# A change to a kernel

A Trainium2 kernel in Tile for eight cores. Each change is traced through the code before it is run; then its result is given, and at the end why.

## The inputs

From the reference program:

~~~python
D_MODEL = 1024
BATCH = 1
SEQ = 512
DEPTH = 2
N_HEADS = 8
Q_LORA = 256
KV_LORA = 128
QK_NOPE = 64
QK_ROPE = 32
QK_DIM = QK_NOPE + QK_ROPE
V_DIM = 64
ATTN_WIDTH = N_HEADS * V_DIM
ROPE_THETA = 10000.0
Q_BLOCK = 128
D_SSM = 512
GROUP_CH = 16
N_GROUPS = D_SSM // GROUP_CH
STATE = 64
DT_MIN = 0.001
DT_MAX = 0.1
D_FF = ((8 * D_MODEL + 3 * 256 - 1) // (3 * 256)) * 256
IN_COLS = Q_LORA + KV_LORA + QK_ROPE + D_SSM + 2 * D_MODEL
EPS = 1e-6
kernel_name = "mla_s5_gated_hybrid_encoder"
~~~

The reference program's inputs, by name, type and shape, before any split over the cores:

~~~text
x: bfloat16 [1, 512, 1024]
norm1_g: bfloat16 [2, 1024]
w_in: bfloat16 [2, 1024, 2976]
q_lat_g: bfloat16 [2, 256]
w_uq: bfloat16 [2, 256, 768]
kv_lat_g: bfloat16 [2, 128]
w_uk: bfloat16 [2, 128, 512]
w_uv: bfloat16 [2, 128, 512]
q_norm_g: bfloat16 [2, 96]
k_norm_g: bfloat16 [2, 96]
w_attn_up: bfloat16 [2, 512, 1024]
ssm_lam_re: bfloat16 [2, 2, 32, 64]
ssm_lam_im: bfloat16 [2, 2, 32, 64]
ssm_log_dt: bfloat16 [2, 2, 32]
ssm_b_re: bfloat16 [2, 2, 32, 64, 16]
ssm_b_im: bfloat16 [2, 2, 32, 64, 16]
ssm_c_re: bfloat16 [2, 2, 32, 16, 64]
ssm_c_im: bfloat16 [2, 2, 32, 16, 64]
ssm_d: bfloat16 [2, 512]
w_glu: bfloat16 [2, 512, 2048]
w_o: bfloat16 [2, 1024, 1024]
norm2_g: bfloat16 [2, 1024]
w_ffn_gate: bfloat16 [2, 1024, 2816]
w_ffn_up: bfloat16 [2, 1024, 2816]
w_ffn_down: bfloat16 [2, 2816, 1024]
~~~

## The kernel

This version passes the check below. Parts that the changes do not touch are left out, as marked.

~~~python
import math
from contextlib import ExitStack
import ml_dtypes
import numpy as np
import concourse.bass as bass
from concourse import mybir
ALU = mybir.AluOpType
AF = mybir.ActivationFunctionType
AX = mybir.AxisListType
BF = mybir.dt.bfloat16
F32 = mybir.dt.float32
FH = mybir.dt.float16
# ... lines 13 to 15 left out
NL = 2
SEQ = 512
FF = 352
FT = (128, 128, 96)
# ... lines 20 to 36 left out
def _consts():
# ... lines 38 to 54 left out
    ch = 8.0 * np.arange(64)
    kv = np.concatenate([np.arange(9), ch, np.arange(9)[::-1], ch]).astype(np.float32)
# ... lines 57 to 60 left out
    cf = np.concatenate([pair, np.tile(kv, (128, 1)), sg, 2 * math.pi * (1 - 1e-6) * sg[:, 1:2]], 1).astype(np.float32)
# ... lines 62 to 66 left out
    return ident, cb, cf, rope
def kernel(tc, ins, outs):
    nc = tc.nc
    V, S, T, D = nc.vector, nc.scalar, nc.tensor, nc.sync
# ... lines 71 to 82 left out
    P = InOrder()
# ... lines 84 to 89 left out
    with ExitStack() as es:
# ... lines 91 to 93 left out
        wk = es.enter_context(tc.sbuf_pool(name="wk", bufs=1))
        ps = es.enter_context(tc.psum_pool(name="ps", bufs=3))
        def mm(nm):
            return ps.tile([128, 512], F32, name=nm, tag="mm", bufs=3)
        def sm(nm, shape=(128, 512), dt=F32):
            return ps.tile(list(shape), dt, name=nm, tag="sm", bufs=3)
        def bb(nm, shape=(128, 512), dt=F32):
            return ps.tile(list(shape), dt, name=nm, tag="bb", bufs=2)
# ... lines 102 to 116 left out
        for ch in range(2):
            D.dma_start(out=xb[ch * 64:ch * 64 + 64, :], in_=ins["x"][0][:, ch * 512:ch * 512 + 512])
        cf = cp.tile([128, cf_np.shape[1]], F32, name="cf")
        S.dma_start(out=cf[:], in_=cf_d[:])
# ... lines 121 to 124 left out
        P.dma_start(out=ldt[:], in_=ins["ssm_log_dt"][:, :, :].rearrange("l d g -> (l d g)").partition_broadcast(128))
# ... lines 126 to 135 left out
        pair = cf[:, 0:128]
        kv = [cf[:, 128:201], cf[:, 201:274]]
        sgn = cf[:, 274:275]
        sgn2 = cf[:, 275:276]
        s2pi = cf[:, 276:277]
        glat = cp.tile([128, NL, 256], BF, name="glat")
        qkg = cp.tile([128, NL, 2, 96], BF, name="qkg")
        ropet = cp.tile([128, 64], F32, name="ropet")
        gx = wk.tile([128, 512], BF, name="gx", tag="a1")
        g2 = wk.tile([2, 2, NL, 512], BF, name="g2", tag="ya")
        gT = cp.tile([128, 2, NL, 8], F32, name="gT")
        wlat, wug, wuq, wuk, wuv, wau, wgl, wo, wfu, wfd = ({} for _ in range(10))
        def wsl(l):
            return ins["w_in"][l].rearrange("(k p) c -> p k c", p=128)
        def load_lat(l, h):
            if h == 0:
                wlat[l] = wp.tile([128, 8, 416], BF, name=f"wlat{l}", tag="wlat")
            return [D.dma_start(out=wlat[l][:, h * 4:h * 4 + 4, :], in_=wsl(l)[:, h * 4:h * 4 + 4, 0:416])]
# ... lines 154 to 160 left out
        def load_u(l):
            t = wug[l] = wp.tile([128, 8, 320], BF, name=f"wug{l}", tag="wug")
            return [D.dma_start(out=t[:, :, 0:64], in_=wsl(l)[:, :, bass.ds(pid * 64 + 416, 64)])]
# ... lines 164 to 167 left out
        def load_br(l):
# ... lines 169 to 172 left out
            t = wau[l] = wp.tile([128, 4, 128], BF, name=f"wau{l}", tag="wau")
            return r + [D.dma_start(out=t[:], in_=ins["w_attn_up"][l].rearrange("(p j) c -> p j c", j=4))]
        def load_o(l):
            t = wo[l] = wp.tile([128, 8, 1024], BF, name=f"wo{l}", tag="wo")
            wsrc = ins["w_o"][l].rearrange("(k p) c -> p k c", p=128)
            return [D.dma_start(out=t[:, h * 2:h * 2 + 2], in_=wsrc[:, h * 2:h * 2 + 2]) for h in range(4)]
        def load_f(l):
            t = wfu[l] = wp.tile([128, 8, 2, FF], BF, name=f"wfu{l}", tag="wfu")
            r = []
            for h in range(2):
                for z, nm in enumerate(("w_ffn_gate", "w_ffn_up")):
                    wsrc = ins[nm][l].rearrange("(k p) c -> p k c", p=128)
                    for ch in range(2):
                        k0 = ch * 4 + h * 2
# ... lines 187 to 191 left out
        def load_gx():
            for ch in range(2):
                D.dma_start(out=gx[ch * 64:ch * 64 + 64, :], in_=ins["norm1_g"][0:1, ch * 512:ch * 512 + 512].partition_broadcast(64))
        def load_g2():
            for n, nm in enumerate(("norm1_g", "norm2_g")):
                D.dma_start(out=g2[:, n], in_=ins[nm][:, :].rearrange("l (c f) -> c l f", c=2))
        def behind(dmas, mm_):
            for d in dmas:
                tc.add_manual_dep(d.ins, mm_.ins.name,
                                  mybir.DependencyInfo(mybir.DependencyClass.Sync, mybir.DependencyReason.DATA))
        load_gx()
        load_lat(0, 0)
        pid = D.partition_id()
        load_lat(0, 1)
# ... lines 206 to 211 stand in the diff
            D.dma_start(out=cin[:, :, z, :], in_=ins[nm][:, :, :, :, :].rearrange("l d g c p -> (g c) (l d) p"))
        D.dma_start(out=ropet[:], in_=rope_d[bass.ds(pid * 128, 128), :])
# ... lines 214 to 220 stand in the diff
        cg = cp.tile([128, NL, 2, 32], F32, name="cg")
        sgt = cp.tile([128, NL, 2, 32], F32, name="sgt")
        def rope_tables(l, E):
            for z in range(2):
                E.tensor_tensor(cg[:, l, z, :], ropet[:, 0:32], qkg[:, l, z, 64:96], op=ALU.mult)
                E.tensor_tensor(sgt[:, l, z, 0:16], ropet[:, 32:48], qkg[:, l, z, 80:96], op=ALU.mult)
                E.tensor_tensor(sgt[:, l, z, 16:32], ropet[:, 48:64], qkg[:, l, z, 64:80], op=ALU.mult)
        st = {}
        bpad = cp.tile([128, 8, 240], FH, name="bpad")
        V.memset(bpad[:], 0.0)
        lam = cp.tile([128, 2, 16], F32, name="lam")
        dt = cp.tile([128, 16], F32, name="dt")
        are = cp.tile([128, 16], F32, name="are")
# ... lines 234 to 238 left out
        def tab_lam():
            plam = bb("plam", (128, 2, 16), BF)
# ... lines 241 to 253 left out
        def tab_small(l):
# ... lines 255 to 260 left out
            V.tensor_scalar(r9[:], t9[:], MAGIC, MAGIC, op0=ALU.add, op1=ALU.subtract)
            V.tensor_tensor(t9[:], t9[:], r9[:], op=ALU.subtract)
            sin9 = st["sin9"] = cp.tile([128, 8, 9], F32, name=f"sin9{l}", tag="sin9")
            S.activation(r9[:], t9[:], AF.Sin, scale=math.pi)
            S.activation(sin9[:], t9[:], AF.Sin, scale=2 * math.pi * (1 - 1e-6))
# ... lines 266 to 281 left out
        def tab_rnd(l, E):
            turn, rnd = st["turn"], st["rnd"]
            E.tensor_scalar(rnd[:], turn[:], MAGIC, MAGIC, op0=ALU.add, op1=ALU.subtract)
            E.tensor_tensor(turn[:], turn[:], rnd[:], op=ALU.subtract)
        def tab_sin(l):
            turn, rnd = st["turn"], st["rnd"]
            sinR = st["sinR"] = cp.tile([128, 8, 64], FH, name=f"sinR{l}", tag="sinR")
            S.activation(rnd[:], turn[:], AF.Sin, scale=math.pi)
            S.activation(sinR[:], turn[:], AF.Sin, scale=s2pi)
            S.activation(rnd[:], rnd[:], AF.Square)
        def tab_cos(l):
            mag = st["mag"]
            cos9 = st["cos9"] = cp.tile([128, 8, 9], F32, name=f"cos9{l}", tag="cos9")
            V.tensor_scalar(cos9[:], st["r9"][:], -2.0, 1.0, op0=ALU.mult, op1=ALU.add)
# ... lines 296 to 299 left out
        def tab_rot(l):
            cosR = st["cosR"] = cp.tile([128, 8, 64], FH, name=f"cosR{l}", tag="cosR")
            if l == 0:
                S.activation(cosR[:], st["rnd"][:], AF.Copy, scale=-2.0, bias=1.0)
            else:
                P.tensor_scalar(cosR[:], st["rnd"][:], -2.0, 1.0, op0=ALU.mult, op1=ALU.add)
        def tab_den(l):
# ... lines 307 to 311 left out
            V.tensor_tensor(den[:], den[:], dn2[:], op=ALU.add)
            V.reciprocal(den[:], den[:])
        def tab_b(l, E, mid=None):
# ... lines 315 to 330 left out
            E.tensor_tensor(cre[:], cre[:], tq[:], op=ALU.add)
# ... lines 332 to 337 left out
        def tab_bb(l):
# ... lines 339 to 349 left out
            V.tensor_tensor(bb1[:], bb1[:], tb[:], op=ALU.add)
# ... lines 351 to 353 left out
        def tab_in(z):
            if z == 0:
                st["pb"] = bb("pb", (128, 2, 16, 16), BF)
# ... lines 357 to 366 left out
        def tab_c0():
            pc = st["pc"] = bb("pc", (128, 2, 4, 64), BF)
# ... lines 369 to 371 left out
        def tab_c1(nms):
            pc = st["pc"]
            for nm, z, sc in (("c1", 0, sgn2), ("c2", 1, -1.0), ("c1s", 0, -1.0), ("c2s", 1, sgn)):
                if nm in nms:
                    t = st[nm] = cp.tile([128, 16, 16], BF, name=nm)
                    S.activation(t[:].rearrange(fl), pc[:, z].rearrange(fl), AF.Copy, scale=sc)
        def tab_d():
            pcd = bb("pcd", (128, 8), BF)
            T.transpose(pcd[:], din[:].rearrange(fl), ident[0:8, 0:8])
            st["pcd"] = pcd
        S1, TG, GA, GB = {}, {}, {}, {}
        dgc = cp.tile([128, 8, 128], BF, name="dgc")
        def tab_dg(l):
            for g in range(4):
                if l == 0:
                    S.activation(dgc[:, g, :], ident, AF.Copy, scale=dcol[:, g:g + 1])
                else:
                    P.tensor_scalar_mul(dgc[:, l * 4 + g, :], ident, dcol[:, l * 4 + g:l * 4 + g + 1])
        def tab_wb(l, z, E, ds=range(2)):
# ... lines 391 to 396 left out
            for d in ds:
                ks = slice(7, None, -1) if d == 0 else slice(8, 0, -1)
                E.tensor_tensor(t[:, d * 4:d * 4 + 4], pw_[:, d * 4:d * 4 + 4, ks].unsqueeze(3).to_broadcast(s4),
                                bb_[:, :, d * 4:d * 4 + 4].rearrange("p c a -> p a c").unsqueeze(2).to_broadcast(s4), op=ALU.mult)
        def tab_wsum(l, E):
            E.tensor_tensor(st["wb"][:], st["wt0"][:], st["wt1"][:], op=ALU.add)
        def tab_s1(l):
            wb = st["wb"]
            s1 = S1[l] = cp.tile([128, 8, 128], FH, name=f"s1_{l}", tag="s1_")
            pS = bb(f"pS{l}", (128, 8, 128), FH)
            for dg in range(8):
                T.transpose(pS[:, dg, :], wb[:, dg].rearrange(fl), identh[:])
            st["pS"] = pS
        def tab_s1c(l):
            S.copy(S1[l][:], st["pS"][:])
        GSP = {"a": ("c1", "c2", ALU.add, GA), "b": ("c2s", "c1s")}
        def tab_gm(l, nm, z, E):
            t = st[f"g{nm}{z}"] = cp.tile(sh9, FH, name=f"gt{z}{nm}_{l}", tag=f"gt{z}{nm}")
            c = st[GSP[nm][z]]
            GB[(l, nm, z)] = t
            r = []
            for ds in (slice(0, 4), slice(4, 8)) if E is P else (slice(0, 8),):
                sh = [128, ds.stop - ds.start, 9, 16]
                r.append(E.tensor_tensor(t[:, ds], (st["pr"], st["pi"])[z][:, ds].unsqueeze(3).to_broadcast(sh),
                                         c[:, l * 8 + ds.start:l * 8 + ds.stop].unsqueeze(2).to_broadcast(sh), op=ALU.mult))
            return r
        def tab_ga(l, nm, E):
            _, _, op, dst = GSP[nm]
            t = dst[l] = cp.tile(sh9, FH, name=f"g{nm}{l}", tag=f"g{nm}")
            E.tensor_tensor(t[:], st[f"g{nm}0"][:], st[f"g{nm}1"][:], op=op)
# ... lines 427 to 433 stand in the diff
                for ti in range(8):
                    bpf = bpad[:, g, (7 - ti) * 16:(7 - ti) * 16 + 128]
                    bpb = bpad[:, 4 + g, (7 - ti) * 16:(7 - ti) * 16 + 128]
                    T.matmul(pT[:, o + ti * 16:o + 128], lhsT=bpf, rhs=ga[:, g, 0:8 - ti, :].rearrange(fl), start=(ti == 0), stop=False)
                    if ti == 0:
                        T.matmul(pT[:, o:o + 128], lhsT=ident, rhs=dgc[:, l * 4 + g, :], start=False, stop=False)
                    T.matmul(pT[:, o:o + (ti + 1) * 16], lhsT=bpb, rhs=ga[:, 4 + g, 8 - ti:9, :].rearrange(fl), start=False, stop=(ti == 7))
        def tab_tg(l):
            tg = TG[l] = cp.tile([128, 4, 128], FH, name=f"tg{l}", tag="tg")
            S.copy(tg[:].rearrange(fl), st["pT"][:])
        def split(src, nm, tag, shape, eng=None):
            hi = wk.tile(shape, FH, name=f"{nm}hi", tag=f"{tag}hi")
# ... lines 446 to 453 left out
        def warm(n):
# ... lines 455 to 457 left out
            dm = mm(f"warm{nwarm[0]}")
            for _ in range(n):
                T.matmul(dm[:], lhsT=xb[:, 0:128], rhs=xb[:], start=True, stop=True)
        def spare(pt_, n):
            for _ in range(n):
                T.matmul(pt_[:, 256:512], lhsT=xb[:, 0:128], rhs=xb[:, 0:256], start=True, stop=True)
        def fill(w):
            w() if callable(w) else warm(w)
        def norm(xr, n, l, nm, prec, w=(0, 0)):
# ... lines 467 to 470 left out
            pss = sm(f"pss{nm}")
            T.matmul(pss[:, 0:1], lhsT=pair, rhs=ss[:], start=True, stop=True)
            ms = wk.tile([128, 1], F32, name=f"ms{nm}", tag="ms")
            V.tensor_scalar(ms[:], pss[:, 0:1], 1.0 / 1024, EPS, op0=ALU.mult, op1=ALU.add)
# ... lines 475 to 479 left out
            if prec:
                V.tensor_copy(identh[:], ident)
                x32 = wk.tile([128, 512], F32, name=f"x32{nm}", tag="zs")
# ... lines 483 to 485 left out
            def tr(z, src, h):
                hs = slice(h * 256, h * 256 + 256)
                ov = owns[z][:].rearrange("p k r -> p (k r)")
                pt = sm(f"pt{nm}{z}{h}", (128, 256), FH)
                for b in range(2):
                    T.transpose(pt[:, b * 128:b * 128 + 128], src[:, h * 256 + b * 128:h * 256 + b * 128 + 128], identh[:])
                V.tensor_copy(ov[:, hs], pt[:])
                return ov[:, hs]
# ... lines 494 to 514 left out
        class Deferred:
            def __init__(self, n, l, nm, rs, s_prev, base):
# ... lines 517 to 524 left out
                self.hs = wk.tile([128, 1], F32, name=f"hs{nm}", tag="dhs", bufs=2)
                P.tensor_scalar_mul(self.hs[:], self.s[:], 0.5)
                self.bs = base
            def base(self):
                self.x = wk.tile([128, 512], F32, name=f"xs{self.nm}", tag="xsc")
                S.activation(self.x[:], self.bs[:], AF.Copy, scale=self.s[:])
            def add(self, p0, p1, cs, src):
                V.scalar_tensor_tensor(self.x[p0:p1, cs], src, self.hs[p0:p1], self.x[p0:p1, cs], op0=ALU.mult, op1=ALU.add)
# ... lines 533 to 536 left out
            def half(self, h):
                ks = slice(h * 4, h * 4 + 4)
                pt = ps.tile([128, 4, 64], F32, name=f"pt{self.nm}{h}", tag="mm", bufs=3)
                for b in range(2):
                    T.transpose(pt[:, b * 2:b * 2 + 2].rearrange("p a b -> p (a b)"),
                                self.x[:, h * 256 + b * 128:h * 256 + b * 128 + 128], identf[:])
                V.tensor_tensor(self.own[:, ks], pt[:], gT[:, self.n, self.l, ks].unsqueeze(2).to_broadcast([128, 4, 64]), op=ALU.mult)
            def send(self, h):
                ov = self.own[:].rearrange("p k r -> p (k r)")
                bcast(self.allx[h][:], ov[:, h * 256:h * 256 + 256], "R p f -> S p R f", False, f"x{h}")
# ... lines 547 to 551 left out
            def rms(self):
                nm = self.nm
                pss = sm(f"pss{nm}")
                for h in range(2):
                    m_ = T.matmul(pss[:, 0:1], lhsT=pair, rhs=self.ss[:, h:h + 1], start=(h == 0), stop=(h == 1))
                ms = wk.tile([128, 1], F32, name=f"ms{nm}", tag="ms")
                V.tensor_scalar(ms[:], pss[:, 0:1], 1.0 / 1024, self.es[:], op0=ALU.mult, op1=ALU.add)
                rs = self.rs = wk.tile([128, 1], F32, name=f"rs{nm}", tag="rs")
                P.tensor_tensor(rs[:], ms[:], mhalf[:, 0:1], op=ALU.pow)
                return m_
            def factor(self):
                nm = self.nm
                dg = wk.tile([64, 64], F32, name=f"dg{nm}", tag="dgf")
                V.tensor_scalar_mul(dg[:], identf[0:64, 0:64], self.rs[0:64])
                pc_ = self.pc = sm(f"pcr{nm}")
                T.matmul(pc_[:, 0:64], lhsT=ones[:], rhs=dg[:], start=True, stop=True)
# ... lines 568 to 571 left out
            def factor_send(self):
# ... lines 573 to 575 left out
                self.cf = self.c[:].rearrange("p r f -> p (r f)")
# ... lines 577 to 581 left out
        KORD = [(b * 2 + ch, ch * 4 + b) for b in range(4) for ch in range(2)]
        W = {"n1": (6, 6), "n2": (7, 7), "lat1": 3, "wo": 9, "ffn": 12}
# ... lines 584 to 589 left out
        for l in range(NL):
# ... lines 591 to 593 left out
            else:
                owns, allx = [nd.own], nd.allx
            pl = (mm if l else sm)(f"pl{l}")
            no = len(owns)
            def lat_mm(z, ks, first, last):
                own = owns[z]
                for i, (kx, kw) in enumerate(ks):
                    st_, sp_ = first and i == 0, last and i == len(ks) - 1
                    T.matmul(pl[0:64, 0:256], lhsT=own[:, kx, :], rhs=wlat[l][:, kw, 0:256], start=st_, stop=sp_)
                    m_ = T.matmul(pl[64:128, 0:160], lhsT=own[:, kx, :], rhs=wlat[l][:, kw, 256:416], start=st_, stop=sp_)
                return m_
            if l == 0:
# ... lines 606 to 613 left out
                nf = Deferred(1, 0, "f0", rs1, None, xr)
                nf.base()
# ... lines 616 to 619 left out
            else:
                nd.rms()
                mlat = lat_mm(0, KORD, True, True)
                nd.factor()
            t_br = load_br(l)
            pu = (mm if l else bb)(f"pu{l}")
            def u_mm(i0, i1):
                for i, (kx, kw) in list(enumerate(KORD))[i0:i1]:
                    m_ = T.matmul(pu[0:64, :], lhsT=wug[l][:, kw, 0:64], rhs=xk(allx, kx), start=(i == 0), stop=(i == 7))
                return m_
            tgate, pgts = {}, {}
            def gate(z, i0=0, i1=8):
                if i0 == 0:
                    pgts[z] = (mm, sm)[z](f"pgt{l}{z}")
# ... lines 634 to 647 stand in the diff
            lscr = wk.tile([128, 256], BF, name=f"lscr{l}", tag="lscr")
            lss = wk.tile([128, 2], F32, name=f"lss{l}", tag="lss")
            krp = wk.tile([128, 32], F32, name=f"krp{l}", tag="krp")
            krs = wk.tile([128, 1], F32, name=f"krs{l}", tag="krs")
            lms = wk.tile([128, 2], F32, name=f"lms{l}", tag="lms")
            le = wk.tile([128, 2], F32, name=f"le{l}", tag="le")
            lrs = wk.tile([128, 2], F32, name=f"lrs{l}", tag="lrs")
            if l:
                rsx = wk.tile([128, 1], F32, name="rsx", tag="rsx")
                P.tensor_tensor(rsx[:], nd.rs[:], nd.rs[:], op=ALU.mult)
            krr = wk.tile([128, 32], F32, name=f"krr{l}", tag="krr")
            lat32 = wk.tile([128, 256], F32 if prec else FH, name=f"lat32{l}", tag="y2" if prec else "lath")
            if prec:
                V.memset(lat32[64:128, 128:256], 0.0)
            for rows, cols, n in ((slice(0, 64), slice(0, 256), 256), (slice(64, 128), slice(0, 128), 128)):
                if l == 0:
                    V.tensor_tensor(lat32[rows, 0:n], pl[rows, cols], glat[rows, l, 0:n], op=ALU.mult)
                else:
                    V.scalar_tensor_tensor(lat32[rows, 0:n], pl[rows, cols], nd.rs[rows], glat[rows, l, 0:n], op0=ALU.mult, op1=ALU.mult)
            for rows in (slice(0, 64), slice(64, 128)):
                V.tensor_copy(krr[rows], pl[64:128, 128:160])
            lparts = split(lat32[:], f"lat{l}", "lat", [128, 256], V) if prec else [lat32]
            S.activation(lscr[64:128, 0:128], pl[64:128, 0:128], AF.Square, scale=128 ** -0.5, accum_out=lss[64:128, 1:2])
            S.activation(lscr[0:64], pl[0:64, 0:256], AF.Square, scale=1.0 / 16, accum_out=lss[0:64, 0:1])
            P.tensor_copy(lss[0:64, 1:2], lss[64:128, 1:2])
            P.tensor_copy(lss[64:128, 0:1], lss[0:64, 0:1])
            def lat_rs():
                if l == 0:
                    P.tensor_scalar_add(lms[:], lss[:], EPS)
                else:
                    P.tensor_scalar(lms[:], lss[:], rsx[:], EPS, op0=ALU.mult, op1=ALU.add)
                P.tensor_tensor(lrs[:], lms[:, 1:2].to_broadcast([128, 2]), ph[:], op=ALU.pow)
                P.tensor_tensor(le[:], lms[:], e96[:], op=ALU.mult)
            if l:
                nd.factor_row()
                nd.factor_send()
# ... lines 684 to 686 left out
            for z, lp in enumerate(lparts):
                plt = sm(f"plt{l}{z}", (128, 2, 64), FH)
                plt2 = ps.tile([128, 64], FH, name=f"plu{l}{z}", tag="mm", bufs=3)
# ... lines 690 to 699 left out
            else:
                P.tensor_scalar(krp[:], krr[:], nd.rs[:], lrs[:, 0:1], op0=ALU.mult, op1=ALU.mult)
                for h in range(2):
                    hs = slice(h * 256, h * 256 + 256)
                    V.scalar_tensor_tensor(xr[:, hs], dsums[h][:, hs], 0.5, x2[:, hs], op0=ALU.mult, op1=ALU.add)
# ... lines 705 to 707 left out
            def k_rope():
# ... lines 709 to 711 left out
                P.tensor_tensor(kr1[:], kr1[:], ktmp[:], op=ALU.add)
# ... lines 713 to 715 left out
            pk = sm(f"pk{l}")
            pq = sm(f"pq{l}")
            pv = sm(f"pv{l}")
# ... lines 719 to 722 left out
            for z, latT in enumerate(latTs):
                for k in range(2):
                    for hh in range(2):
                        T.matmul(pq[hh * 64:hh * 64 + 64, 0:384], lhsT=latT[:, k],
                                 rhs=wuq[l][:, k, hh * 384:hh * 384 + 384],
                                 start=(z == 0 and k == 0), stop=(z == no - 1 and k == 1))
            T.matmul(pv[0:64, :], lhsT=latTs[0][:, 2], rhs=wuv[l][:], start=True, stop=True)
            qst = wk.tile([128, 8], F32, name=f"qst{l}", tag="qst")
            qrs = wk.tile([128, 8], F32, name=f"qrs{l}", tag="qrs")
            qscr = wk.tile([128, 640], F32, name=f"qscr{l}", tag="zs")
            S.activation(qscr[:, 384:640], pk[:, 0:256], AF.Square)
            S.activation(qscr[:, 0:384], pq[:, 0:384], AF.Square)
            S.activation(lscr[:, 0:32], krp[:], AF.Square, accum_out=krs[:])
# ... lines 736 to 742 stand in the diff
                tab_in(1)
                tab_c0()
                tab_d()
                gate(0, 0, 4)
            vs = wk.tile([64, 512], FH, name=f"vs{l}", tag="vs")
# ... lines 748 to 755 stand in the diff
            V.reduce_sum(qst[:, 4:8], qscr[:, 384:640].rearrange("p (h d) -> p h d", h=4), axis=AX.X)
            V.tensor_scalar(qst[:, 4:8], qst[:, 4:8], krs[:], 1.0 / 96, op0=ALU.add, op1=ALU.mult)
            V.tensor_scalar_add(qst[:, 4:8], qst[:, 4:8], le[:, 1:2])
            P.tensor_tensor(qrs[:, 4:8], qst[:, 4:8], mhalf[:, 4:8], op=ALU.pow)
            V.reduce_sum(qst[:, 0:4], qscr[:, 0:384].rearrange("p (h d) -> p h d", h=4), axis=AX.X)
            V.tensor_scalar_add(qst[:, 0:4], qst[:, 0:4], le[:, 0:1])
            P.tensor_tensor(qrs[:, 0:4], qst[:, 0:4], mhalf[:, 0:4], op=ALU.pow)
            if l == 0:
                rope_tables(0, V)
                k_rope()
            ut = wk.tile([64, 512], FH, name=f"ut{l}", tag="ut")
            if l == 0:
                S.copy(ut[:], pu[0:64, :])
                tab_in(2)
                tab_c1(("c1", "c2"))
                tab_rnd(0, V)
                tab_sin(0)
                tab_rot(0)
                tab_c1(("c2s", "c1s"))
                S.copy(dcol[:], st["pcd"][:])
# ... lines 776 to 784 stand in the diff
                tab_gm(1, "b", 0, P)
            def ssm_shuffle():
                pug = bb(f"pug{l}")
                for g in range(4):
                    for tau in range(8):
                        T.matmul(pug[:, g * 64:g * 64 + 64], lhsT=eg[0:64, g, (7 - tau) * 16:(7 - tau) * 16 + 128],
                                 rhs=ut[:].rearrange("p (n t) -> p t n", t=8)[:, tau, :], start=(tau == 0), stop=(tau == 7))
                return pug
            qd = F32 if prec else FH
            k1 = wk.tile([128, 4, 64], F32, name=f"k1{l}", tag="k1")
            V.tensor_tensor(k1[:], pk[:, 0:256].rearrange("p (h d) -> p h d", h=4),
                            qkg[:, l, 1, 0:64].unsqueeze(1).to_broadcast([128, 4, 64]), op=ALU.mult)
# ... lines 797 to 805 left out
            kqp = {}
            def kq_split(nm):
                kqp[nm] = split(kqf[nm][:], f"{nm}f{l}", f"{nm}s", [128, 4, 96]) if prec else [kqf[nm]]
            def kq_send(nm):
                parts = kqp[nm]
                np_ = len(parts)
                ksend = wk.tile([96, 2, 4, np_, 64], FH, name=f"{nm}snd{l}", tag=f"{nm}snd")
                for y, qp in enumerate(parts):
                    pqk = sm(f"p{nm}{l}{y}", (128, 4, 2, 64), FH)
                    for j in range(4):
                        T.transpose(pqk[0:96, j].rearrange(fl), qp[:, j, :], identh[:])
                    dst = ksend[:, :, :, y, :].rearrange("p h j r -> p j h r")
                    if y == 0 and nm == "q" and l == 0:
                        V.tensor_copy(dst, pqk[0:96])
                    else:
                        kqp[nm + "c"] = S.copy(dst, pqk[0:96])
# ... lines 822 to 833 stand in the diff
            if l == 0:
                tab_wsum(0, V)
# ... lines 836 to 858 stand in the diff
                    for l2 in range(NL):
                        for b in range(4):
# ... lines 861 to 879 stand in the diff
            behind((t_o[2:] if l == 0 else t_br) + t_f[:8], mpz)
            cR = st["cosR"][:].rearrange(fl)
            sR = st["sinR"][:].rearrange(fl)
            za = wk.tile([128, 512], FH, name=f"za{l}", tag="za")
            zb = wk.tile([128, 512], FH, name=f"zb{l}", tag="zb")
            zs = wk.tile([128, 512], FH, name=f"zs{l}", tag="zsh")
            zc = wk.tile([128, 8, 64], FH, name=f"zc{l}", tag="zc")
            zn = wk.tile([128, 8, 64], FH, name=f"zn{l}", tag="zn")
            pSs, pes, oas, oTs = {}, {}, [], []
            def att_s(t):
                pS_ = pSs[t] = mm(f"pS_{l}{t}")
                terms = [(0, 0)] if not prec else [(0, 0), (0, 1), (1, 0)]
                for ti, (qa, ka) in enumerate(terms):
                    m_ = T.matmul(pS_[:], lhsT=qT[:, qa, 2 * t:2 * t + 2, :].rearrange(fl),
# ... lines 894 to 897 left out
            def att_x(t):
# ... lines 899 to 903 left out
                pes[t] = [pe, sme]
            def att_n(t):
                rse = wk.tile([128, 1], F32, name=f"rse{l}{t}", tag="rse", bufs=4)
                V.reciprocal(rse[:], pes[t][1][:])
                dgs = wk.tile([128, 128], FH, name=f"dgs{l}{t}", tag="dgs", bufs=2)
                V.tensor_scalar_mul(dgs[:], ident, rse[:])
                pes[t].append(dgs)
            def att_p(t):
                pe, _, dgs = pes[t]
                pp = sm(f"pp{l}{t}")
                for kq in range(4):
                    T.matmul(pp[:, kq * 128:kq * 128 + 128], lhsT=pe[:, kq * 128:kq * 128 + 128],
                             rhs=dgs[:], start=True, stop=True)
                pes[t].append(pp)
            def att_c(t):
                pT_ = wk.tile([128, 512], FH, name=f"pT_{l}{t}", tag="pT_", bufs=2)
                S.copy(pT_[:], pes[t][3][:])
                pes[t].append(pT_)
# ... lines 922 to 928 stand in the diff
                oT = oTs[-1]
                V.tensor_copy(oT[:, (t % 2) * 128:(t % 2) * 128 + 128], po[0:64, 0:128])
                if t % 2:
                    oa = wk.tile([128, 4, 256], FH, name=f"oa{l}{t // 2}", tag=f"oa{t // 2}")
# ... lines 933 to 941 stand in the diff
            V.tensor_tensor_scan(zs[:], st["dec"][:].rearrange(fl), za[:], 0.0, op0=ALU.mult, op1=ALU.add)
            V.tensor_tensor(zc[:].rearrange(fl), zs[:], cR, op=ALU.mult)
            V.tensor_tensor(zn[:].rearrange(fl), zs[:], sR, op=ALU.mult)
            att_s(0)
            if l == 0:
                tab_t(0, range(4))
                tab_tg(0)
            att_s(1)
# ... lines 950 to 957 stand in the diff
                T.matmul(py[:, o:o + 64], lhsT=TG[l][:, g, :], rhs=ug[:, g, :], start=True, stop=False)
                for ti, (tab, zz) in enumerate(((ga, zc), (GB[(l, "b", 0)], zn), (GB[(l, "b", 1)], zn))):
                    T.matmul(py[:, o + 1:o + 64], lhsT=tab[:, g, 1:9, :].rearrange(fl), rhs=zz[:, g, 0:63], start=False, stop=False)
                    T.matmul(py[:, o:o + 63], lhsT=tab[:, 4 + g, 0:8, :].rearrange(fl), rhs=zz[:, 4 + g, 62::-1],
                             start=False, stop=(ti == 2))
            att_s(2)
            y2 = wk.tile([128, 256], F32, name=f"y2{l}", tag="y2")
            S.activation(y2[:], py[:, 0:256], AF.Square)
            att_x(1)
            V.tensor_scalar(y2[:], y2[:], 0.044715, 1.0, op0=ALU.mult, op1=ALU.add)
            V.tensor_tensor(y2[:], y2[:], py[:, 0:256], op=ALU.mult)
# ... lines 969 to 974 stand in the diff
            V.scalar_tensor_tensor(yg[:].rearrange(fl), y2[:], 1.0, py[:, 0:256], op0=ALU.add, op1=ALU.mult)
# ... lines 976 to 983 stand in the diff
                    T.matmul(pyv[:, tau, :], lhsT=ft[:, tau, (3 - g) * 16:(3 - g) * 16 + 64], rhs=yg[:, g, :],
                             start=(g == 0), stop=(g == 3))
# ... lines 986 to 997 stand in the diff
            att_c(2)
# ... lines 999 to 1005 stand in the diff
            pz = [bb(f"pzz{l}0"), bb(f"pzz{l}1"), sm(f"pzz{l}2")]
            a1 = wk.tile([128, 512], FH, name=f"a1{l}", tag="a1")
            mT = wk.tile([128, 8, 64], FH, name=f"mT{l}", tag="mT")
            tz = wk.tile([128, 512], FH, name=f"tz{l}", tag="tz")
            b1 = wk.tile([128, 512], FH, name=f"b1{l}", tag="b1")
            c1 = wk.tile([128, 512], FH, name=f"c1_{l}", tag="xl")
            HS = [slice(0, 256), slice(256, 512)]
            for j in range(4):
                T.matmul(pz[0][:], lhsT=wgl[l][:, j, 0:128], rhs=ya[:, j, :], start=(j == 0), stop=(j == 3))
            V.tensor_tensor(c1[:], tgate[1][:], pz[0][:], op=ALU.mult)
            for h in range(2):
                for j in range(4):
                    T.matmul(pz[1 + h][:, HS[h]], lhsT=wgl[l][:, j, 128:256], rhs=ya[:, j, HS[h]], start=(j == 0), stop=(j == 3))
                S.activation(tz[:, HS[h]], pz[1 + h][:, HS[h]], AF.Tanh, scale=0.25)
# ... lines 1020 to 1028 stand in the diff
            mA = wk.tile([128, 8, 64], FH, name=f"mA{l}", tag="mA")
            bcast(mA[:], mT[:], "R p S f -> S p R f", True, "m")
            if l + 1 < NL:
                rope_tables(l + 1, P)
                tab_mag(l + 1)
# ... lines 1034 to 1053 stand in the diff
            for h in range(2):
                hs = slice(h * 256, h * 256 + 256)
                V.scalar_tensor_tensor(x2[:, hs], pw[h][:, hs], 0.5, xr[:, hs], op0=ALU.mult, op1=ALU.add)
            warm(4)
            nf.rms()
            warm(4)
            if l + 1 < NL:
                nd = Deferred(0, l + 1, "a1", nf.rs, nf.s, x2)
            def ffn_tables():
                tab_small(l + 1)
                tab_rnd(l + 1, V)
                tab_den(l + 1)
                tab_sin(l + 1)
# ... lines 1067 to 1069 left out
                nd.base()
# ... lines 1071 to 1077 left out
            pgu = [[(mm, bb)[f](f"pgu{l}{f}{z}") for z in range(2)] for f in range(2)]
            def up(pt_, f, z, i0, i1):
                for i, (kx, kw) in list(enumerate(KORD))[i0:i1]:
                    m_ = T.matmul(pt_[0:FT[f], :], lhsT=wfu[l][:, kw, z, f * 128:f * 128 + FT[f]], rhs=xk(allx2, kx),
                                  start=(i == 0), stop=(i == 7))
                return m_
            for f in range(2):
                for z in range(2):
                    m_ = up(pgu[f][z], f, z, 0, 4)
                    if f == 0 and z == 0:
                        mark0 = m_
                        nf.factor()
                        nf.factor_row()
                        nf.factor_send()
                        nf.column()
                        if l + 1 < NL:
                            ffn_tables()
            tts, gcs = [], []
            def f_g(f):
# ... lines 1097 to 1099 left out
                V.tensor_tensor(gc[0:fw], pgu[f][0][0:fw], nf.cf[0:fw], op=ALU.mult)
                S.activation(tt[0:fw], gc[0:fw], AF.Tanh, scale=0.5)
                tts.append(tt)
                gcs.append(gc)
            def f_t(f):
                fw = FT[f]
                V.scalar_tensor_tensor(gcs[f][0:fw], tts[f][0:fw], 1.0, gcs[f][0:fw], op0=ALU.add, op1=ALU.mult)
# ... lines 1107 to 1115 left out
            pgu.append([mm(f"pgu{l}20")])
# ... lines 1117 to 1121 left out
            if l + 1 < NL:
                behind(load_qkv(l + 1) + load_u(l + 1) + load_gates(l + 1) + load_o(l + 1), mark0)
                tab_rot(l + 1)
                tab_dec(l + 1)
                tab_gm(l + 1, "a", 0, P)
                tab_gm(l + 1, "a", 1, P)
            f_t(1)
            f_h(1)
            pgu[2].append(mm(f"pgu{l}21"))
            up(pgu[2][1], 2, 1, 0, 8)
            f_g(2)
            if l + 1 < NL:
# ... lines 1134 to 1137 left out
            dsums = [sm(f"dsum{l}{h}") for h in range(2)]
            last = l + 1 == NL
# ... lines 1140 to 1144 left out
            def down(p):
                n, c0 = p // 2, p * 256
                dp = wk.tile([128, 4, 256], FH, name=f"dp{l}{p}", tag="dp", bufs=3)
                pds = [(mm if q < 2 else bb)(f"pd{l}{p}{q}") for q in range(4)]
# ... lines 1149 to 1156 left out
                for q in range(4):
                    dmm(q, (2,) if p == 0 else (0, 1, 2))
                    if q % 2 == 0 and not (q == 2 and not last and p in (1, 2)):
                        V.tensor_scalar_mul(dp[:, q], pds[q][:, 0:256], nf.col[:, q:q + 1])
                    else:
                        S.activation(dp[:, q], pds[q][:, 0:256], AF.Copy, scale=nf.col[:, q:q + 1])
                da = das[p] = wk.tile([128, 4, 256], FH, name=f"da{l}{p}", tag="da", bufs=3)
                bcast(da[:].rearrange(fl), dp[:].rearrange(fl), "R (S i) f -> S (R i) f", True, f"d{p}", own=da[:], i=16)
            def dsm(p):
                n, c0 = p // 2, (p % 2) * 256
                hn, cs = slice(n * 64, n * 64 + 64), slice(c0, c0 + 256)
# ... lines 1168 to 1170 left out
                if not last:
                    nd.add(n * 64, n * 64 + 64, cs, dsum[hn, cs])
                else:
                    V.scalar_tensor_tensor(xo[hn, cs], dsum[hn, cs], 0.5, x2[hn, cs], op0=ALU.mult, op1=ALU.add)
            def fin(p):
                    n, c0 = p // 2, (p % 2) * 256
                    hn, cs = slice(n * 64, n * 64 + 64), slice(c0, c0 + 256)
# ... lines 1178 to 1181 left out
            if last:
                xaw = wp.tile([128, 8, 1024], BF, name="xaw", tag="wo")
# ... lines 1184 to 1192 left out
                    fin(p)
            else:
                down(0)
                tab_wb(l + 1, 0, V, (1,))
                down(2)
                tab_wsum(l + 1, V)
                down(1)
                tab_ga(l + 1, "a", V)
                dsm(0)
                down(3)
                nd.alloc()
                dsm(2)
                nd.half(0)
# ... lines 1206 to 1212 stand in the diff
                nd.square(1)
~~~

## The check

Each version is built for the chip and then run in the instruction-level simulator with its race detector on. The run must end, and the outputs must be finite and agree with the reference within bounds. A version can fail by a data race, a semaphore race, a deadlock, NaN or inf, wrong values, a read of memory that it has not written, or a refusal by the build. The simulator fills memory that was never written with NaN and refuses most reads of bytes that still belong to an earlier tile. Tile gives a tile its slot at its first write; tiles of one tag take their slots in the order in which the code first writes them, while other ready work may be reordered; a deadlock over slots is found when the kernel is built.

## Change 1, to the kernel above

~~~diff
--- before.py
+++ after.py
@@ -206,6 +206,7 @@
         D.dma_start(out=glat[0:64], in_=ins["q_lat_g"][:, :].partition_broadcast(64))
         D.dma_start(out=glat[64:128, :, 0:128], in_=ins["kv_lat_g"][:, :].partition_broadcast(64))
         load_qkv(0)
+        load_u(0)
         cin = cp.tile([64, 4, 3, 64], BF, name="cin")
         din = cp.tile([8, 8, 16], BF, name="din")
         for z, nm in ((0, "ssm_c_re"), (1, "ssm_c_im"), (2, "ssm_c_re")):
@@ -214,7 +215,6 @@
         D.dma_start(out=qkg[:, :, 0, :], in_=ins["q_norm_g"][:, :].partition_broadcast(128))
         D.dma_start(out=qkg[:, :, 1, :], in_=ins["k_norm_g"][:, :].partition_broadcast(128))
         D.dma_start(out=din[:], in_=ins["ssm_d"][:, :].rearrange("l (g c) -> (l g) c", c=16).unsqueeze(1).to_broadcast([8, 8, 16]))
-        load_u(0)
         D.dma_start(out=cb[:], in_=cb_d[:])
         xr = xb
         identh = cp.tile([128, 128], FH, name="identh")
@@ -427,7 +427,7 @@
         def tab_t(l, gs):
             ga = GA[l]
             if gs[0] == 0:
-                st["pT"] = (bb if l else sm)(f"pT{l}")
+                st["pT"] = (mm if l else sm)(f"pT{l}")
             pT = st["pT"]
             for g in gs:
                 o = g * 128
@@ -634,14 +634,13 @@
                 for i, (kx, kw) in list(enumerate(KORD))[i0:i1]:
                     m_ = T.matmul(pgts[z][:], lhsT=wug[l][:, kw, 64 + z * 128:192 + z * 128], rhs=xk(allx, kx), start=(i == 0), stop=(i == 7))
                 return m_
-            def gate_t(z):
+            gss = {}
+            def gate_v(z):
+                gs = gss[z] = wk.tile([128, 512], F32, name=f"gs{z}", tag="zs")
+                V.tensor_tensor(gs[:], pgts[z][:], nd.cf, op=ALU.mult)
+            def gate_s(z):
                 t_ = tgate[z] = wk.tile([128, 512], FH, name=f"tg{l}{z}", tag=f"tgate{z}")
-                if l == 0:
-                    S.activation(t_[:], pgts[z][:], AF.Tanh, scale=0.5)
-                else:
-                    gs = wk.tile([128, 512], F32, name=f"gs{z}", tag="zs")
-                    V.tensor_tensor(gs[:], pgts[z][:], nd.cf, op=ALU.mult)
-                    S.activation(t_[:], gs[:], AF.Tanh, scale=0.5)
+                S.activation(t_[:], gss[z][:] if l else pgts[z][:], AF.Tanh, scale=0.5)
             def gate_u(z):
                 t_ = tgate[z]
                 V.tensor_scalar(t_[:], t_[:], 1.0, (1.0, 0.25)[z], op0=ALU.add, op1=ALU.mult)
@@ -736,7 +735,7 @@
             if l:
                 u_mm(4, 8)
                 tab_s1(1)
-                gate(0, 0, 6)
+                tab_t(1, (0, 1))
             else:
                 t_o = load_o(0)
                 behind(t_o[:2], u_mm(0, 8))
@@ -748,8 +747,6 @@
             S.activation(vs[:], pv[0:64, :], AF.Copy, scale=lrs[0:64, 1:2])
             if l:
                 tab_s1c(l)
-                tab_t(1, (2, 3))
-                tab_tg(l)
             vt = wk.tile([128, 4, 64], FH, name=f"vt{l}", tag="vt")
             bcast(vt[:].rearrange("p q f -> p (q f)"), vs[:], "R (q i) (S f) -> S (R i) (q f)", True, "v",
                   own=vt[:], q=4, i=16, f=64)
@@ -776,9 +773,10 @@
                 tab_dg(0)
                 tab_bb(0)
                 tab_wb(0, 1, V, (0,))
+                tab_gm(0, "a", 0, P)
                 tab_wb(0, 1, P, (1,))
                 tab_wb(0, 0, V, (0,))
-                tab_gm(0, "a", 0, P)
+                tab_gm(0, "b", 0, P)
             else:
                 V.tensor_tensor(ut[:], pu[0:64, :], nd.cf[0:64], op=ALU.mult)
                 nf = Deferred(1, l, f"f{l}", nd.rs, nd.s, xr)
@@ -822,12 +820,20 @@
                 kt = wk.tile([96, np_, 8, 64], FH, name=f"{nm}t{l}", tag=f"{nm}t")
                 bcast(kt[:], ksend[:].rearrange("p h j z f -> p (h j) z f"), "R p S z f -> S p z R f", True, f"{nm}t")
                 return kt
+            def state_mm():
+                pz1 = bb(f"pz1{l}")
+                pz2 = bb(f"pz2{l}")
+                for dg in range(8):
+                    o = slice(dg * 64, dg * 64 + 64)
+                    ur = ug[:, dg % 4, :] if dg < 4 else ug[:, dg % 4, ::-1]
+                    T.matmul(pz1[:, o], lhsT=S1[l][:, dg, 0:128], rhs=ur, start=True, stop=True)
+                    T.matmul(pz2[0:64, o], lhsT=S1[l][:, dg, 64:128], rhs=ur, start=True, stop=True)
+                    mpz = T.matmul(pz2[64:128, o], lhsT=S1[l][:, dg, 0:64], rhs=ur, start=True, stop=True)
+                return pz1, pz2, mpz
             pug = ssm_shuffle()
             ug = wk.tile([128, 4, 64], FH, name=f"ug{l}", tag="ug")
             if l:
                 S.copy(ug[:].rearrange(fl), pug[:, 0:256])
-                gate(0, 6, 8)
-                gate(1, 0, 2)
             else:
                 tab_wb(0, 0, V, (1,))
             kq_split("k")
@@ -836,23 +842,28 @@
             kT = kq_send("k")
             if l:
                 behind(tab_gm(1, "b", 1, P), kqp["kc"])
+                pz1, pz2, mpz = state_mm()
+                tab_t(1, (2, 3))
+                tab_tg(l)
+                gate(0)
             else:
-                tab_gm(0, "a", 1, P)
+                behind(tab_gm(0, "b", 1, P), kqp["kc"])
                 S.copy(ug[:].rearrange(fl), pug[:, 0:256])
                 tab_s1(0)
-                tab_s1c(0)
                 gate(0, 4, 8)
+                gate(1, 0, 4)
             V.tensor_tensor(q1[:, :, 64:96], pqv[:, :, 64:96], cg[:, l, 0, :].unsqueeze(1).to_broadcast([128, 4, 32]), op=ALU.mult)
             V.tensor_tensor(qtmp[:, :, 0:16], pqv[:, :, 80:96], sgt[:, l, 0, 0:16].unsqueeze(1).to_broadcast([128, 4, 16]), op=ALU.mult)
             V.tensor_tensor(qtmp[:, :, 16:32], pqv[:, :, 64:80], sgt[:, l, 0, 16:32].unsqueeze(1).to_broadcast([128, 4, 16]), op=ALU.mult)
             V.tensor_tensor(q1[:, :, 64:96], q1[:, :, 64:96], qtmp[:], op=ALU.add)
             V.tensor_tensor(qf[:], q1[:], qrs[:, 0:4].unsqueeze(2).to_broadcast([128, 4, 96]), op=ALU.mult)
+            if l == 0:
+                tab_gm(0, "a", 1, V)
             kq_split("q")
             if l == 0:
-                gate(1, 0, 4)
+                tab_s1c(0)
+                pz1, pz2, mpz = state_mm()
                 qT = kq_send("q")
-                tab_gm(0, "b", 0, P)
-                tab_gm(0, "b", 1, P)
                 V.tensor_copy(identf[:], ident)
                 pg2 = sm("pg2", (128, 2, NL, 4, 2))
                 for n in range(2):
@@ -861,19 +872,10 @@
                             T.matmul(pg2[:, n, l2, b], lhsT=g2[:, n, l2, b * 128:b * 128 + 128], rhs=ident[0:2, 0:2], start=True, stop=True)
                 V.tensor_copy(gT[:].rearrange("p n l k -> p (n l k)"), pg2[:].rearrange("p n l b c -> p (n l b c)"))
                 tab_ga(0, "a", V)
-            pz1 = bb(f"pz1{l}")
-            pz2 = bb(f"pz2{l}")
-            for dg in range(8):
-                o = slice(dg * 64, dg * 64 + 64)
-                ur = ug[:, dg % 4, :] if dg < 4 else ug[:, dg % 4, ::-1]
-                T.matmul(pz1[:, o], lhsT=S1[l][:, dg, 0:128], rhs=ur, start=True, stop=True)
-                T.matmul(pz2[0:64, o], lhsT=S1[l][:, dg, 64:128], rhs=ur, start=True, stop=True)
-                mpz = T.matmul(pz2[64:128, o], lhsT=S1[l][:, dg, 0:64], rhs=ur, start=True, stop=True)
             if l:
-                gate(1, 2, 6)
                 qT = kq_send("q")
                 nf.base()
-                mpz = gate(1, 6, 8)
+                mpz = gate(1)
             else:
                 gate(1, 4, 8)
             t_f = load_f(l)
@@ -922,7 +924,7 @@
             def att_o(t):
                 po = sm(f"po{l}{t}")
                 for kq in range(4):
-                    T.matmul(po[0:64, 0:128], lhsT=vt[:, kq, :], rhs=pes[t][4][:, kq * 128:kq * 128 + 128],
+                    m_ = T.matmul(po[0:64, 0:128], lhsT=vt[:, kq, :], rhs=pes[t][4][:, kq * 128:kq * 128 + 128],
                              start=(kq == 0), stop=(kq == 3))
                 if t % 2 == 0:
                     oTs.append(wk.tile([64, 256], FH, name=f"oT{l}{t // 2}", tag="oT", bufs=2))
@@ -933,9 +935,10 @@
                     bcast(oa[:].rearrange("p j f -> p (j f)"), oT[:], "R (i j) f -> S (R i) (j f)", False, f"o{t // 2}",
                           own=oa[:], j=4, i=16)
                     oas.append(oa)
+                return m_
             if l == 0:
-                gate_t(0)
-                gate_t(1)
+                gate_s(0)
+                gate_s(1)
             V.tensor_tensor(za[:], pz1[:], cR, op=ALU.mult)
             V.tensor_tensor(zb[:], pz2[:], sR, op=ALU.mult)
             V.tensor_tensor(za[:], za[:], zb[:], op=ALU.add)
@@ -950,8 +953,6 @@
             py = bb(f"py{l}")
             pyt = bb(f"pyt{l}")
             att_x(0)
-            if l:
-                gate_t(0)
             ga = GA[l]
             for g in range(4):
                 o = g * 64
@@ -969,6 +970,8 @@
             att_n(0)
             att_s(3)
             att_p(0)
+            if l:
+                gate_v(0)
             S.activation(y2[:], y2[:], AF.Tanh, scale=math.sqrt(2 / math.pi))
             att_c(0)
             yg = wk.tile([128, 4, 64], FH, name=f"yg{l}", tag="yg")
@@ -976,8 +979,8 @@
             att_x(2)
             att_n(1)
             if l:
-                gate_t(1)
-            spare(pyt, 3)
+                gate_s(0)
+            spare(pyt, 2)
             pyv = pyt[0:64, :].rearrange("p (n t) -> p t n", t=8)
             for tau in range(8):
                 for g in range(4):
@@ -986,12 +989,12 @@
             att_x(3)
             att_p(1)
             att_c(1)
-            att_n(2)
-            att_p(2)
             yt = wk.tile([64, 512], FH, name=f"yt{l}", tag="yt")
             V.tensor_copy(yt[:], pyt[0:64, :])
             ya = wk.tile([128, 4, 512], FH, name=f"ya{l}", tag="ya")
             bcast(ya[:].rearrange("p j f -> p (j f)"), yt[:], "R (i j) f -> S (R i) (j f)", False, "y", own=ya[:], j=4, i=16)
+            att_n(2)
+            att_p(2)
             att_o(0)
             att_n(3)
             att_o(1)
@@ -999,7 +1002,10 @@
             att_p(3)
             att_c(3)
             att_o(2)
-            att_o(3)
+            behind(t_f[8:], att_o(3))
+            if l:
+                gate_v(1)
+                gate_s(1)
             gate_u(0)
             gate_u(1)
             pa = [mm(f"pa{l}{h}") for h in range(2)]
@@ -1020,9 +1026,7 @@
                 V.scalar_tensor_tensor(b1[:, HS[h]], tz[:, HS[h]], 1.0, c1[:, HS[h]], op0=ALU.add, op1=ALU.mult)
             for h in range(2):
                 for j in range(4):
-                    m_ = T.matmul(pa[h][:, HS[h]], lhsT=wau[l][:, j, :], rhs=oas[h][:, j, :], start=(j == 0), stop=(j == 3))
-                if h == 0:
-                    behind(t_f[8:], m_)
+                    T.matmul(pa[h][:, HS[h]], lhsT=wau[l][:, j, :], rhs=oas[h][:, j, :], start=(j == 0), stop=(j == 3))
                 V.tensor_tensor(a1[:, HS[h]], tgate[0][:, HS[h]], pa[h][:, HS[h]], op=ALU.mult)
             V.tensor_tensor(mT[:].rearrange(fl), a1[:], b1[:], op=ALU.add)
             warm(W["wo"])
@@ -1034,20 +1038,26 @@
                 tab_turn(l + 1)
                 tab_dg(l + 1)
             pw = [sm(f"pw{l}{h}") for h in range(2)]
-            for h in range(2):
-                for k in range(8):
+            def pw_mm(h, ks):
+                for k in ks:
                     for ch in range(2):
-                        mpw = T.matmul(pw[h][ch * 64:ch * 64 + 64, h * 256:h * 256 + 256], lhsT=mA[:, k, :],
-                                       rhs=wo[l][:, k, ch * 512 + h * 256:ch * 512 + h * 256 + 256], start=(k == 0), stop=(k == 7))
-                        if h == 0 and k == 0 and ch == 0 and l + 1 < NL:
-                            behind(load_lat(l + 1, 0) + load_lat(l + 1, 1), mpw)
+                        m_ = T.matmul(pw[h][ch * 64:ch * 64 + 64, h * 256:h * 256 + 256], lhsT=mA[:, k, :],
+                                      rhs=wo[l][:, k, ch * 512 + h * 256:ch * 512 + h * 256 + 256], start=(k == 0), stop=(k == 7))
+                return m_
+            m_ = pw_mm(0, (0,))
+            if l + 1 < NL:
+                behind(load_lat(l + 1, 0) + load_lat(l + 1, 1), m_)
+            pw_mm(0, range(1, 8))
             x2 = sp.tile([128, 512], F32, name=f"x2{l}", tag="x2")
             nf.alloc()
-            for h in range(2):
-                hs = slice(h * 256, h * 256 + 256)
-                nf.add(0, 128, hs, pw[h][:, hs])
-                nf.half(h)
-                nf.send(h)
+            pw_mm(1, range(6))
+            nf.add(0, 128, slice(0, 256), pw[0][:, 0:256])
+            nf.half(0)
+            nf.send(0)
+            pw_mm(1, range(6, 8))
+            nf.add(0, 128, slice(256, 512), pw[1][:, 256:512])
+            nf.half(1)
+            nf.send(1)
             allx2 = nf.allx
             for h in range(2):
                 nf.square(h)
@@ -1206,7 +1216,6 @@
                 nd.send(0)
                 nd.square(0)
                 dsm(1)
-                tab_t(1, (0, 1))
                 dsm(3)
                 nd.half(1)
                 nd.send(1)
~~~

### Trace

1. Hunks, in diff order.
- `load_u(0)` moves ahead of the `cin`/`din` loads.
- `tab_t` takes `pT1` from `mm` instead of `bb`; layer 0 stays in `sm`.
- `gate_t` splits into `gate_v` (V, PSUM to `gs`, tag `zs`) and `gate_s` (S, Tanh into `tgate`).
- Layer 1 replaces `gate(0, 0, 6)` by `tab_t(1, (0, 1))`; the later `tab_t`/`tab_tg` are taken out.
- `tab_gm(0,"a",0,P)` moves up and `tab_gm(0,"b",0,P)` joins it.
- `state_mm()` wraps the `pz1`/`pz2` matmuls (tag `bb`). Layer 1 calls it after `kq_send("k")`, layer 0 before `kq_send("q")`. `gate(0)` and `gate(1)` are regrouped, and `tab_gm(0,"a",1)` goes to V.
- `att_o` returns `m_`; the layer 1 gate steps go late; `spare` is 2; `att_n(2)`/`att_p(2)` follow the y broadcast; `t_f[8:]` hangs on `att_o(3)`.
- `pw_mm` splits the `pw` matmuls, so that `nf.add`, `nf.half(0)` and `nf.send(0)` for half 0 stand inside those of half 1; `tab_t(1,(0,1))` leaves the layer 0 tail.

2. `load_u(0)` earlier: does its index exist? It uses `bass.ds(pid * 64 + 416, 64)`, and `pid = D.partition_id()` stands between the two `load_lat(0, ...)` calls, above the insertion. It allocates `wug[0]` itself, so the name is bound.

3. `pT1` in `mm` (three slots). Layer 1's printed `mm` order is `pl1`, `pu1`, `plu10`, `pT1`, `pgt10`, `pS_10..13`. At `tab_t(1,(0,1))` a slot must come free. Every printed reader of `pl1` (`lat32`, `krr`, the two `lscr` Squares) is issued earlier, so `pl1` gives it. `pgt10` then needs one: `pu1` is read by `V.tensor_tensor(ut[:], pu[0:64, :], ...)`, ahead of `gate(0)`. No cycle there.

4. Is the layer 1 table input ready? `ga = GA[1]` comes from `tab_ga(l + 1, "a", V)` in the layer 0 tail, `dgc` from `tab_dg(l + 1)`. The call moved later than its old place, so every input stays earlier. Groups 0, 1 and then 2, 3 share one bank. Each g opens with `start=(ti == 0)` and ends with `stop=(ti == 7)` before the next opens. The Trainium skill's PSUM page says a first matmul clears the bits of the whole bank but not the data, so finished groups keep their sums. `tab_tg(l)` follows group 3.

5. Layer 1 `gate_v(0)` now comes after `att_s(2)` and `att_s(3)`. Does `pgt10` starve `mm`? At `att_s(2)`, `pgt10`, `pS_10` and `pS_11` fill the three slots. `att_x(0)` is already issued, and its body is left out, though the softmax of `pSs[0]` is its purpose. With `pS_10` released, `pS_12` takes its slot. `att_x(1)` precedes `att_s(3)`, so `pS_13` takes that of `pS_11`. Even if `pS_12` had to await `pgt10`, `gate_v(0)` needs only `pgt10` and `nd.cf`. The V work ahead of it (`y2` from `py`, `att_n(0)`) hangs on matmuls issued before `att_s(2)`. There is no loop either way.

6. `pgt11` holds an `sm` slot until `gate_v(1)`, after `att_o(3)`. Two slots then serve `pp` and `po`. `pp0` is freed by `att_c(0)` and `pp1` by `att_c(1)`. `pp2` takes one slot; `po0` the other, freed by the copy into `oT`; then `po1` likewise. `att_c(2)` frees `pp2`, `pp3` goes in, `att_c(3)` frees it, and `po2`, `po3` follow. At most two are live together, and `gate_v(1)` precedes `pzz12`.

7. `gs` tiles, tag `zs`, one buffer. `gs0` is written by `gate_v(0)` and read by `gate_s(0)`, issued after `att_n(1)`. `gs1` is first written by `gate_v(1)` later still. `qscr`, the earlier holder, was last read by the `reduce_sum` lines. In layer 0 the expression `gss[z][:] if l else pgts[z][:]` never touches the empty dict. `nd.cf` is read later than before; `nf`'s own `factor_send` comes after the attention block.

8. `tab_gm(0,"b",0,P)`: are its inputs written? `GSP["b"][0]` is `"c2s"`, and `tab_c1(("c2s", "c1s"))` stands above it. `st["pr"]` is the operand `tab_gm(0,"a",0)` already uses at this spot; its writer is in left-out lines. Tag `gt0b` differs from `gt0a`, so neither displaces the other. `"b",1` reads `c1s` from the same call.

9. `behind(tab_gm(0, "b", 1, P), kqp["kc"])` at layer 0: is the key set? The V branch needs `nm == "q"`, so for k both parts take `kqp[nm + "c"] = S.copy(...)`. `tab_gm` returns a list of two P instructions. The copy rests on k transposes that are issued earlier, so the edge points backwards and cannot loop through P's order.

10. `tab_gm(0, "a", 1, V)` as one instruction: `[128, 8, 9, 16]` has three free dims, which suits the 3-D patterns of a DVE tensor_tensor. The operands broadcast to `sh`, partitions all start at 0, and it runs after `tab_c1(("c1","c2"))` and before `tab_ga(0, "a", V)`.

11. `state_mm` and `bb` (two slots). Layer 0: `pug` is freed by `S.copy(ug...)`, `pS0` by `tab_s1c(0)`, both issued before the call; `pz1` and `pz2` take the two. Layer 1: `pS1` is freed by `tab_s1c(l)`, `pug` by its `S.copy`. `ug` and `S1[l]` are bound by then. `py` and `pyt` come after `za`/`zb` have read the pair.

12. Layer 0 `gate(1, 0, 4)` allocates `pgt01` in `sm` while `pq` is still to be read by V. Live are `pq`, a k-transpose tile draining through S, and `pgt01`. The two q-transpose tiles get the `pq` slot after `qf` and the other slot. `gate(1, 4, 8)` completes the group in its own bank. `gate_s(1)` frees it before `tab_t(0, ...)` opens `pT0`.

13. `pw_mm`: `range(6)` and `range(6, 8)` give k=0..7 once for h=1; `(0,)` and `range(1, 8)` do so for h=0. Start and stop fall on k=0 and 7. `pw[0]` and `pw[1]` are separate banks, and the two `ch` halves write different quadrants. Each `nf.add` follows the stop of its half. `m_` is returned before `behind` uses it.

14. `behind(t_f[8:], att_o(3))`: `m_` is the po matmul, which needs `vt` and `pT_`, not the weights `t_f` brings. The `pa` matmuls no longer feed the edge. `spare(pyt, 2)` scribbles columns that `pyv` later starts afresh.

15. Broadcast order: k, q, y, o0, o1, m stay in that order; `bcast` itself is left out, so its semaphores cannot be judged here. The late gate reads of `allx` precede the m broadcast through `tgate`.

16. Weighing: no fault follows from the printed lines. The riskiest new access is `gate_v(0)` holding `pgt10` past `att_s(2)` and `att_s(3)`; `att_x(0)` and `att_x(1)`, issued before them, close it by freeing the score tiles. The forecast is that the version passes, with residual doubt over the left-out `bcast` and `att_x` lines.

Verdict before the run: it passes the check (chance of passing: 79 in 100).

### Result

The version passed the check.

## Why change 1 passed

A near version deadlocked:

~~~text
concourse.bass_interp.DeadlockException: Deadlock detected!
Tile ya0_960 (needed by I-962, InstRemoteDMABroadcastHostgenTriggerAnt from kernel.py::508) is waiting for a slot of tag 'ya' of pool 'wk' (bufs=1); all of that tag's slots are held by g2_145.
Tile allxf01_1124 (needed by I-1157, InstRemoteDMABroadcastHostgenTriggerAnt from kernel.py::508) is waiting for a slot of tag 'allx1' of pool 'wk' (bufs=1); all of that tag's slots are held by allxa01_238.
Tile pz20_650 (needed by I-652, InstMatmult from kernel.py::830) is waiting for a slot of tag 'bb' of pool 'ps' (bufs=2); all of that tag's slots are held by pS0_631, pz10_649.
[cut]
~~~

From that version to this one:

~~~diff
--- before.py
+++ after.py
@@ -853,5 +853,4 @@
                 gate(0, 4, 8)
                 gate(1, 0, 4)
-                pz1, pz2, mpz = state_mm()
             V.tensor_tensor(q1[:, :, 64:96], pqv[:, :, 64:96], cg[:, l, 0, :].unsqueeze(1).to_broadcast([128, 4, 32]), op=ALU.mult)
             V.tensor_tensor(qtmp[:, :, 0:16], pqv[:, :, 80:96], sgt[:, l, 0, 0:16].unsqueeze(1).to_broadcast([128, 4, 16]), op=ALU.mult)
@@ -864,4 +863,5 @@
             if l == 0:
                 tab_s1c(0)
+                pz1, pz2, mpz = state_mm()
                 qT = kq_send("q")
                 V.tensor_copy(identf[:], ident)
~~~

The place most easily broken is tag `bb`, which has two slots. In layer 0, `tab_s1(0)` fills `pS0` there, and its only printed reader is `S.copy(S1[l][:], st["pS"][:])` in `tab_s1c(0)`. `state_mm()` then writes `pz10` and `pz20`, both `bb`, while `S1[0]`, their lhsT, is allocated in `tab_s1` but filled only by `tab_s1c`.

This version puts `tab_s1c(0)` directly before `pz1, pz2, mpz = state_mm()`. The copy drains `pS0`, `pug0` was drained earlier by `S.copy(ug[:].rearrange(fl), pug[:, 0:256])`, and both slots come free.

The near version called `state_mm()` after `gate(1, 0, 4)`, ahead of `tab_s1c(0)`. Its message says so: `pz20_650` waits for tag `bb`, held by `pS0_631` and `pz10_649`. `pz10` took the slot that `pS0` did not hold. `pS0` could be released only by a copy that the code writes later; that copy writes `S1[0]`, which the state matmuls written before it read, so it must wait for them, those into `pz20` included. The printed part of the message does not list the copy. The `ya` and `allx1` lines wait on tiles that later work would free, so they are likely consequences.

The deciding rule, for `pS0`, has three parts: first writes of one tag go in code order, which is stated with the check; a slot is freed only after its tile's last reader, which the check does not state but which fits the message, where `pS0` still holds its slot; and a write waits for the reads of the same bytes of a tile written before it, as the copy into `S1[0]` does for the state matmuls.

On a chip. No chip run of this version is shown, and a pass in the simulator leaves that open.

The trace in hindsight. The forecast was right. Step 11 decided it: `pS0` is freed by `tab_s1c(0)` before the call, which is exactly what the near version lacked. Its reason for both `bb` slots holds on recount.

Step 6 seats `pp2`, `po0` and `po1` with only two slots beside `pgt11`, then says "At most two are live together". With a `po` freed by its copy into `oT`, two is right. Step 5's order, with `att_x(0)` before `att_s(2)` and `att_x(1)` before `att_s(3)`, agrees with the code.

Steps 5 and 15 rested on the left-out `att_x` and `bcast` bodies; the run settles both for the simulator.

To carry over. When a block of matmuls that allocates PSUM tiles is moved, check that the tiles that must give up a slot of that tag for it have last readers that do not wait for the block, and that the block's own operands are filled by then.
